# A change to a kernel

A Trainium2 kernel in Tile. Each change is traced through the code before it is run; then its result is given, and at the end why.

## The inputs

From the reference program:

~~~python
D_MODEL = 2048
BATCH = 1
SEQ = 256
DEPTH = 2
DEC_BATCH = 8
DEC_SEQ = 8
PAST_LEN = 2048
PAGE_SIZE = 128
S5_WIDTH = D_MODEL // 2
S5_GROUP = 16
S5_GROUPS = S5_WIDTH // S5_GROUP
S5_STATE = 64
LRU_WIDTH = D_MODEL // 2
LRU_BLOCKS = 8
LRU_BLOCK = LRU_WIDTH // LRU_BLOCKS
CONV_WIDTH = 4
LRU_C = 8.0
RET_HEADS = 8
RET_DK = 128
RET_DV = 128
RET_WIDTH = RET_HEADS * RET_DV
RET_CHUNK = 128
ROPE_BASE = 10000.0
NORM_EPS = 1e-6
GN_EPS = 1e-5
IN_SIZES = (S5_WIDTH, S5_WIDTH, LRU_WIDTH, LRU_WIDTH, RET_HEADS * RET_DK, RET_HEADS * RET_DK,
            RET_WIDTH, RET_WIDTH, D_MODEL, D_MODEL, D_MODEL)
N_IN = sum(IN_SIZES)
kernel_name = 'hybrid_s5_rglru_retention_step'
~~~

The reference program's inputs, by name, type and shape:

~~~text
x_prompt: float32 [1, 256, 2048]
x_sample: float32 [8, 8, 2048]
state_s5_re: float32 [2, 8, 64, 64]
state_s5_im: float32 [2, 8, 64, 64]
state_lru: float32 [2, 8, 1024]
state_conv: float32 [2, 8, 3, 1024]
state_ret: float32 [2, 8, 8, 128, 128]
norm_g: float32 [2, 2048]
w_in: float32 [2, 2048, 14336]
s5_lambda_re: float32 [2, 64, 64]
s5_lambda_im: float32 [2, 64, 64]
s5_log_dt: float32 [2, 64]
s5_b_re: float32 [2, 64, 64, 16]
s5_b_im: float32 [2, 64, 64, 16]
s5_c_re: float32 [2, 64, 16, 64]
s5_c_im: float32 [2, 64, 16, 64]
s5_d: float32 [2, 1024]
s5_w_glu: float32 [2, 1024, 1024]
s5_b_glu: float32 [2, 1024]
lru_conv_w: float32 [2, 4, 1024]
lru_conv_b: float32 [2, 1024]
lru_w_a: float32 [2, 8, 128, 128]
lru_b_a: float32 [2, 1024]
lru_w_x: float32 [2, 8, 128, 128]
lru_b_x: float32 [2, 1024]
lru_lambda: float32 [2, 1024]
ret_gn_g: float32 [2, 1024]
w_branch_s5: float32 [2, 1024, 2048]
w_branch_lru: float32 [2, 1024, 2048]
w_branch_ret: float32 [2, 1024, 2048]
w_out: float32 [2, 2048, 2048]
final_norm_g: float32 [2048]
~~~

## The kernel

This version passes the check below. Parts that the changes do not touch are left out, as marked.

~~~python
import math
from contextlib import ExitStack
import numpy as np
import concourse.bass as bass
import concourse.bacc as bacc
import concourse.tile as tile
from concourse import mybir
from concourse.bass_utils import run_bass_kernel_spmd
F32 = mybir.dt.float32
F32R = mybir.dt.float32r
I32 = mybir.dt.int32
AF = mybir.ActivationFunctionType
OP = mybir.AluOpType
PSUM = bass.MemoryType.PSUM
DRAM = bass.MemoryType.DRAM
DEPTH, D, W = 2, 2048, 1024
SEQ, NB, NS, PAST = 256, 8, 8, 2048
# ... lines 18 to 27 stand in the diff
PV = dict(norm=0, s5d=16, bglu=24, convw=32, convb=64, ba=72, bx=80, lam=88, gn=96, fin=104)
NPV = 120
INPUTS = ['x_prompt', 'x_sample', 'state_s5_re', 'state_s5_im', 'state_lru', 'state_conv', 'state_ret',
# ... lines 31 to 34 left out
OUTPUTS = [('y_prompt', (1, SEQ, D)), ('y_sample', (NB, NS, D)),
# ... lines 36 to 39 left out
K_ZP, K_ZS, K_GP, K_G2, K_MC, K_MB, K_VM = 0, 16, 24, 56, 88, 90, 92
NK = 100
def shape_constants():
    f = np.float32
    half = DK // 2
# ... lines 45 to 49 left out
    lg = np.log1p(-np.exp2(-5.0 - np.arange(HEADS)))
# ... lines 51 to 54 left out
    sm = np.zeros((128, NK))
# ... lines 56 to 58 left out
    for h in range(HEADS):
# ... lines 60 to 66 left out
        for s in range(4):
            v = 1.0 if s < 2 else g
            sm[:, K_GP + 4 * h + s] = v
            sm[:, K_G2 + 4 * h + s] = v * v
    for t in range(2):
        sm[:, K_MC + t] = ((p // 16) % 2 == t)
        sm[:, K_MB + t] = (p // 64 == t)
# ... lines 74 to 88 stand in the diff
    def add(self, o, a, b):
        self.tt(o, a, b, OP.add)
# ... lines 91 to 118 stand in the diff
        return self.pvv.tile(shape, dt, name=name, tag="v")
    def rt(self, shape, dt=F32, name="rt"):
        return self.pr.tile(shape, dt, name=name, tag="r")
    def ps(self, name="ps"):
        return self.pside.tile([128, 512], F32, name=name, tag="s")
# ... lines 124 to 141 left out
    def rsqrt_vec(self, out, v, t):
        self.ts(out.bitcast(I32), v.bitcast(I32), 1, OP.logical_shift_right)
        self.ts(out.bitcast(I32), out.bitcast(I32), -1.0, OP.mult, 1597463007.0, OP.add)
        for _ in range(3):
            self.mul(t, out, out)
            self.stt(t, t, -0.5, v, OP.mult, OP.mult)
            self.stt(out, t, 1.5, out, OP.add, OP.mult)
    def constants(self):
        nc, I = self.nc, self.I
# ... lines 151 to 172 stand in the diff
        self.ts(t, p[:, :NPV], 1.0, OP.mult)
        self.pv[l] = t
    def pcol(self, l, key, i):
        c = PV[key] + i
        return self.pv[l][:, c:c + 1]
    def norm_begin(self):
        self.acc = self.vt([128, T], name="acc")
        self.nacc = 0
    def norm_feed(self, k, x32, g):
        xh = self.pxg.tile([128, T], F32R, name="xh", tag=f"xh{k}")
        xl = self.pxg.tile([128, T], F32R, name="xl", tag=f"xl{k}")
        self.copy(xh, x32, scale=g)
        self.stt(xl, x32, g, xh.bitcast(F32), OP.mult, OP.subtract)
        self.xh[k], self.xl[k] = xh, xl
        self.sumsq(x32)
    def sumsq(self, x32):
        if self.nacc == 0:
            self.act(self.acc, x32, AF.Square)
        else:
            sq = self.vt([128, T], name="sq")
# ... lines 193 to 195 left out
    def norm_end(self):
        yield
        p = self.ps()
        self.nc.tensor.matmul(p[:, :T], self.ones, self.acc, start=True, stop=True)
        v = self.vt([128, T])
        t = self.vt([128, T])
        self.ts(v, p[:, :T], 1.0 / D, OP.mult, EPS, OP.add)
        self.rstd = self.pl.tile([128, T], F32, name="rstd", tag="rstd")
# ... lines 204 to 240 stand in the diff
        nxt = [0]
        def col(n=1):
# ... lines 243 to 252 stand in the diff
            b = self.wt([128, 32, 16], name="s5b")
            nc.sync.dma_start(b, I[nm][l].rearrange("(q g) p c -> (g p) q c", g=2))
            B.append(b)
# ... lines 256 to 297 left out
        lamr = self.pl.tile([128, 32], F32, name="lamr", tag="lamr")
        lami = self.pl.tile([128, 32, 2], F32, name="lami", tag="lami")
# ... lines 300 to 302 left out
        self.lamr, self.lami = lamr, lami
        nr, ni = col(), lami[:, :, 1]
        self.ts(nr, lamr, -1.0, OP.add)
        den, t2, cre, cim = col(), col(), col(), col()
# ... lines 307 to 312 left out
        self.add(cre, cre, t2)
        self.mul(cre, cre, den)
        yield
        self.mul(cim, ni, lr0)
# ... lines 317 to 334 stand in the diff
        ct = self.pct.tile([128, 2, 32, 32], F32, name="ct", tag="ct")
        self.ct = ct
        for i, nm in enumerate(('s5_c_re', 's5_c_im')):
# ... lines 338 to 420 stand in the diff
        t2 = self.pcs.tile(sh, F32, name="cs2", tag="cs2")
        g.tensor_tensor(t1, old, lr, op=OP.mult)
        g.tensor_tensor(t2, self.swap(old), li, op=OP.mult)
        g.tensor_tensor(t1, t1, new, op=OP.add)
        g.tensor_tensor(new, t1, t2, op=OP.add)
    def swap(self, a):
        ap = [list(d) for d in a.ap]
        off = a.offset + ap[2][0]
# ... lines 429 to 521 stand in the diff
        self.GH = self.ph.tile([128, 2, 8, T], F32R, name="GH", tag="H")
        for j in range(4):
            self.spawn(self.s5_gelu_pair(j))
# ... lines 525 to 535 left out
        self.act(q, q, AF.Sigmoid, scale=2.0 * math.sqrt(2.0 / math.pi))
# ... lines 537 to 551 left out
    def lru_setup(self, l):
        nc, I = self.nc, self.I
        t = self.pl.tile([128, 20, 8], F32, name="lt", tag="lt")
        lam = self.pv[l][:, PV['lam']:PV['lam'] + 8]
        cs = [t[:, i] for i in range(20)]
        na, e, s, z, q = cs[5:10]
        self.ts(na, lam, -1.0, OP.mult)
        self.tt(na, na, lam, OP.min)
        yield from self.exp_vec(e, na, cs[0:5])
        self.ts(s, e, 2.0, OP.add)
        nc.vector.reciprocal(s, s)
        self.mul(s, s, e)
        self.mul(z, s, s)
        self.ts(q, z, 1.0 / 17, OP.mult)
        for k in (15, 13, 11, 9, 7, 5, 3):
            self.stt(q, q, 1.0 / k, z, OP.add, OP.mult)
        yield
        self.stt(q, q, 1.0, s, OP.add, OP.mult)
# ... lines 570 to 576 stand in the diff
        self.lst = self.pl.tile([128, 8, 36], F32, name="lst", tag="lst")
        yield 2
        p = self.ps()
        for k in range(8):
            nc.tensor.transpose(p[:, k * 32:(k + 1) * 32], r[:, k * 128:(k + 1) * 128], self.ident[:32, :32])
        yield
        self.lin = self.pl.tile([128, 8, 32], F32, name="lin", tag="lin")
        self.copy(self.lin.rearrange("p k r -> p (k r)"), p[:, :256])
# ... lines 585 to 593 stand in the diff
        for n in range(2):
            self.mul(us[:, n, :, 3:], pt[:, n, SEQ:T].rearrange("p (b s) -> p b s", s=NS),
                     self.rstd[:, SEQ:].rearrange("p (b s) -> p b s", s=NS))
# ... lines 597 to 602 left out
        for n in range(2):
            while self.lbusy >= 2:
# ... lines 605 to 610 stand in the diff
                self.stt(xc, u[:, n, k:k + CONVW], self.pcol(l, 'convw', 8 * k + b), xc, OP.mult, OP.add)
            self.copy(self.lst[:, b, 9:12], u[:, n, SEQ:SEQ + 3])
            self.copy(self.lst[:, b, 12:36].rearrange("p (b k) -> p b k", k=3), us[:, n, :, 8:11])
            self.spawn(self.lru_blk(l, b, xc, wg[:, :, n]))
            yield
# ... lines 616 to 649 stand in the diff
        self.copy(self.lst[:, b, 1:9], h[:, S0 + 7:S0 + 85:11])
        while not self.flag.get(('zl', l, j)):
# ... lines 652 to 667 left out
    def lru_out(self, l):
        nc, O = self.nc, self.O
        yield
        o = self.rt([36, W], name="lo")
        for half in range(2):
# ... lines 673 to 682 left out
    def silu_z(self, l, store, key, j, pt):
# ... lines 684 to 691 left out
        self.flag[key, l, j] = True
# ... lines 693 to 699 left out
    def ret_qk(self, l, m, which, pt):
        nc = self.nc
        raw = self.wt([128, 2, T], name="rraw")
# ... lines 703 to 721 left out
        self.ret[which, m] = a
        self.flag[which, l, m] = True
# ... lines 724 to 728 left out
        vt = self.wt([128, 2, 2, 128], name="rvt")
# ... lines 730 to 741 left out
        nc, I, O, sm = self.nc, self.I, self.O, self.sm
# ... lines 743 to 785 left out
        vt, vs = self.ret.pop(('v', m))
        po = []
# ... lines 788 to 812 left out
        v, rs, t = (vv[:, i] for i in range(3))
# ... lines 814 to 820 left out
        on = []
# ... lines 822 to 869 left out
        self.sg[j] = g
        return
        yield
    def merge(self, br, j, pt):
        g = self.sg.pop(j)
        if br == 0:
            if j % 2 == 0:
                self.mg[j // 2] = self.pmg.tile([128, 4, T], F32, name="mg", tag="mg")
# ... lines 878 to 890 left out
    def out_proj(self, l, j, pt):
        nc = self.nc
        xo = self.xo.pop(j)
# ... lines 894 to 909 left out
        self.ytok[j] = yt
# ... lines 911 to 921 left out
        self.xo[j] = x
    def finish(self):
        nc, O = self.nc, self.O
# ... lines 925 to 930 left out
        v, rs, t = (vv[:, i] for i in range(3))
# ... lines 932 to 945 left out
    def blocks(self):
        I = self.I
        for l in range(DEPTH):
# ... lines 949 to 952 left out
            def yb(kind, k):
                return self.yhl[k // 2][:, kind, k % 2]
            def inp(col, fn, *a):
# ... lines 956 to 967 stand in the diff
                yield ('call', lambda l=l, m=m: self.spawn(self.ret_heads(l, m)), ())
                yield inp(C_Q + 256 * m, self.ret_qk, l, m, 'q')
                yield inp(C_K + 256 * m, self.ret_qk, l, m, 'k')
                yield inp(C_V + 256 * m, self.ret_v, l, m)
                yield inp(C_ZR + 256 * m, self.silu_z, l, self.szr, 'zr', m)
            for j in range(4):
                yield inp(C_Z5 + 256 * j, self.silu_z, l, self.sz5, 'z5', j)
            yield ('call', lambda l=l: self.spawn(self.s5_gelu(l)), ())
            yield from self.merge_blocks(l, 1, inp, wb['ret'], yb, C_GR)
# ... lines 977 to 982 stand in the diff
                yield ('call', self.x_prefetch, (l, j))
                yield (w_out[:, 256 * j:256 * j + 256], 16, lambda kind, k: self.M[:, kind, k],
                       self.out_proj, (l, j))
    def merge_blocks(self, l, br, inp, wb, yb, cg):
# ... lines 987 to 989 left out
        for j in range(1, 8):
            yield inp(cg + 256 * j, self.gate, j)
            yield br_blk(j - 1)
        yield br_blk(7)
# ... lines 994 to 1007 stand in the diff
        for b in self.blocks():
            if b[0] == 'call':
                calls.setdefault(nblk, []).append(b[1:])
                continue
# ... lines 1012 to 1018 stand in the diff
                t = self.praw.tile([128, 4, 256], F32, name="raw", tag="raw")
                nc.sync.dma_start(t, b[0][c * 512:(c + 1) * 512, :].rearrange("(k p) n -> p k n", p=128))
                raw[i] = t
        def prep(u):
            i, h = divmod(u, 2)
            if i < len(chunks):
                hi = self.phl.tile([128, 2, 256], F32R, name="whi", tag="whi")
                lo = self.phl.tile([128, 2, 256], F32R, name="wlo", tag="wlo")
                self.split(hi, lo, raw[i][:, 2 * h:2 * h + 2])
# ... lines 1028 to 1049 stand in the diff
                for n in range(2):
                    for kk in range(2):
                        k = 4 * c + 2 * h + kk
                        xh, xl = b[2](0, k), b[2](1, k)
                        o = pt[:, n, :T]
                        cs = slice(n * 128, (n + 1) * 128)
# ... lines 1056 to 1068 stand in the diff
    def build(self):
        tc = self.tc
        with ExitStack() as st:
            def pool(name, bufs, **k):
                return st.enter_context(tc.tile_pool(name=name, bufs=bufs, **k))
# ... lines 1074 to 1077 left out
            self.pxg = pool("pxg", 1)
            self.ph = pool("ph", 1)
            self.pmg = pool("pmg", 4)
# ... lines 1081 to 1087 stand in the diff
            self.pside = pool("pside", 4, space=PSUM)
# ... lines 1089 to 1099 stand in the diff
    arrays = {n: np.ascontiguousarray(inputs[n]) for n in INPUTS}
    arrays.update(consts)
    nc = bacc.Bacc("TRN2", target_bir_lowering=False, num_devices=1, dynamic_dma_scratch_size=1024)
    I = {n: nc.dram_tensor(n, a.shape, mybir.dt.from_np(a.dtype), kind="ExternalInput").ap()
         for n, a in arrays.items()}
    O = {n: nc.dram_tensor(n, s, F32, kind="ExternalOutput").ap() for n, s in OUTPUTS}
# ... lines 1106 to 1109 left out
~~~

## The check

Each version is built for the chip and then run in the instruction-level simulator with its race detector on. The run must end, and the outputs must be finite and agree with the reference within bounds. A version can fail by a data race, a semaphore race, a deadlock, NaN or inf, wrong values, a read of memory that it has not written, or a refusal by the build. The simulator fills memory that was never written with NaN and refuses most reads of bytes that still belong to an earlier tile. Tile gives a tile its slot at its first write; tiles of one tag take their slots in the order in which the code first writes them, while other ready work may be reordered; a deadlock over slots is found when the kernel is built. The race detector takes semaphore waits and drains, with what follows from them, as order. Queue order serves between TensorE's matmuls and transposes, except in the row-tile case below; on another engine it does not order a compute instruction's write after an earlier compute instruction's read, whatever the distance. It also counts as data races, when nothing orders them, two engines on one PSUM bank and 32-partition quadrant, reads included; two matmuls from different row tiles of one tiling mode into one bank and quadrant; and two Pool instructions in which different Q7 cores both read or both write the same 16 partitions, the cores being counted from each operand's start partition. A wait on an engine's compute instruction covers its earlier compute instructions. Most reads of SBUF or PSUM bytes last written under another tensor's name are refused, padding included.

## Change 1, to the kernel above

~~~diff
--- before.py
+++ after.py
@@ -18,10 +18,12 @@
 T = SEQ + NB * NS
 HEADS, DK = 8, 128
 EPS, GN_EPS = 1e-6, 1e-5
+SLOT, BEHIND = 3.26, 99
 C_U5, C_Z5, C_UL, C_ZL, C_Q, C_K, C_V, C_ZR = (i * W for i in range(8))
 C_G5, C_GL, C_GR = 8 * W, 8 * W + D, 8 * W + 2 * D
 N_IN = 8 * W + 3 * D
-HT = 160
+HP, HC = SEQ // 2, SEQ // 2 + 1 + 5 * NB
+HN = HC - 1
 PADW = 3 + SEQ + NB * (NS + 3)
 CONVW = PADW - 3
 S0 = 3 + SEQ
@@ -74,15 +76,20 @@
     for b in range(NB):
         sm[:64, K_VM + b] = (bj == b)
     return dict(c_rope=rope, c_dm=dm.astype(f), c_dms=dms.astype(f), c_sm=sm.astype(f),
-                c_ident=np.eye(128, dtype=f)), [float(np.exp(NS * lg[h])) for h in range(HEADS)]
+                c_ident=np.eye(128, dtype=f), c_pair=np.kron(np.eye(4), np.ones((32, 32))).astype(f)), [float(np.exp(NS * lg[h])) for h in range(HEADS)]
 class Program:
     def __init__(self, nc, tc, I, O, gamma8):
         self.nc, self.tc, self.I, self.O, self.g8 = nc, tc, I, O, gamma8
         self.gens = []
         self.flag = {}
+        self.load = dict(dve=0.0, act=0.0)
+        self.table = None
         self.xh, self.xl, self.yhl, self.szl, self.szr, self.sz5 = ({} for _ in range(6))
-        self.mg, self.sg, self.ret, self.xo, self.pv, self.ytok = ({} for _ in range(6))
+        self.mg, self.sg, self.ret, self.xo, self.pv, self.ytok, self.xin = ({} for _ in range(7))
+    def dve(self, o, rate=1.04):
+        self.load['dve'] += 0.065 + rate * 1e-3 * math.prod(o.shape[1:])
     def tt(self, o, a, b, op):
+        self.dve(o)
         self.nc.vector.tensor_tensor(o, a, b, op=op)
     def mul(self, o, a, b):
         self.tt(o, a, b, OP.mult)
@@ -91,28 +98,43 @@
     def sub(self, o, a, b):
         self.tt(o, a, b, OP.subtract)
     def ts(self, o, a, s1, op0, s2=None, op1=None):
+        self.dve(o, 0.6)
         if op1 is None:
             self.nc.vector.tensor_scalar(o, a, s1, None, op0=op0)
         else:
             self.nc.vector.tensor_scalar(o, a, s1, s2, op0=op0, op1=op1)
     def stt(self, o, a, s, b, op0, op1):
+        self.dve(o)
         self.nc.vector.scalar_tensor_tensor(o, a, s, b, op0=op0, op1=op1)
     def act(self, o, a, f, **k):
+        self.load['act'] += 0.08 + 0.92e-3 * math.prod(o.shape[1:])
+        if f not in (AF.Copy, AF.Square) and f != self.table:
+            self.load['act'] += 1.3
+            self.table = f
         self.nc.scalar.activation(o, a, f, **k)
     def copy(self, o, a, **k):
-        self.nc.scalar.activation(o, a, AF.Copy, **k)
-    def spawn(self, g):
-        self.gens.append([g, 0])
+        self.act(o, a, AF.Copy, **k)
+    def spawn(self, g, late=0):
+        e = [g, 0, late]
+        self.gens.append(e)
+        self.gens.sort(key=lambda e: e[2])
+        return e
     def step(self):
+        for k in self.load:
+            self.load[k] = max(0.0, self.load[k] - SLOT)
         for e in list(self.gens):
             if e[1] > 0:
                 e[1] -= 1
                 continue
-            try:
-                r = next(e[0])
-                e[1] = (r or 1) - 1
-            except StopIteration:
-                self.gens.remove(e)
+            if max(self.load.values()) > BEHIND:
+                continue
+            self.advance(e)
+    def advance(self, e):
+        try:
+            r = next(e[0])
+            e[1] = (r or 1) - 1
+        except StopIteration:
+            self.gens.remove(e)
     def wt(self, shape, dt=F32, name="wt"):
         return self.pw.tile(shape, dt, name=name, tag="w")
     def vt(self, shape, dt=F32, name="vt"):
@@ -151,22 +173,26 @@
         pc = self.pc
         self.ident = pc.tile([128, 128], F32, name="ident")
         nc.scalar.dma_start(self.ident, I['c_ident'])
+        self.pmask = pc.tile([128, 128], F32, name="pmask")
+        nc.scalar.dma_start(self.pmask, I['c_pair'])
         self.sm = pc.tile([128, NK], F32, name="sm")
         nc.scalar.dma_start(self.sm, I['c_sm'])
         self.ones = pc.tile([128, 128], F32, name="ones")
         nc.vector.memset(self.ones, 1.0)
     def params(self, l):
         nc, I = self.nc, self.I
-        row = self.wt([NPV, 128], name="prow")
+        q = nc.sync if l else nc.scalar
+        row = self.vt([NPV, 128], name="prow")
         def ld(key, src, n):
-            nc.scalar.dma_start(row[PV[key]:PV[key] + n, :], src.rearrange("(k p) -> k p", p=128))
+            q.dma_start(row[PV[key]:PV[key] + n, :], src.rearrange("(k p) -> k p", p=128))
         ld('norm', I['norm_g'][l], 16)
         ld('fin', I['final_norm_g'], 16)
         for key, nm in (('s5d', 's5_d'), ('bglu', 's5_b_glu'), ('convb', 'lru_conv_b'), ('ba', 'lru_b_a'),
                         ('bx', 'lru_b_x'), ('lam', 'lru_lambda'), ('gn', 'ret_gn_g')):
             ld(key, I[nm][l], 8)
-        nc.scalar.dma_start(row[PV['convw']:PV['convw'] + 32, :],
+        q.dma_start(row[PV['convw']:PV['convw'] + 32, :],
                             I['lru_conv_w'][l].rearrange("k (b p) -> (k b) p", p=128))
+        yield 2
         p = self.ps()
         nc.tensor.transpose(p[:, :NPV], row, self.ident[:NPV, :NPV])
         t = self.pc.tile([128, NPV], F32, name=f"pv{l}")
@@ -204,37 +230,26 @@
         self.rsqrt_vec(self.rstd, v, t)
     def rs2(self, n=2):
         return self.rstd[:, None, :].to_broadcast([128, n, T])
-    def load_x(self):
+    def x_load(self, q):
         nc, I = self.nc, self.I
-        xp = I['x_prompt'][0].rearrange("(c p) d -> p c d", p=128)
-        xs = I['x_sample'].rearrange("b s d -> (b s) d")
-        self.norm_begin()
-        xt = {}
-        def ld(q):
-            a = self.rt([128, 2, 512], name="xin")
-            nc.sync.dma_start(a, xp[:, :, q * 512:(q + 1) * 512])
-            b = self.wt([64, 512], name="xsin")
-            nc.scalar.dma_start(b, xs[:, q * 512:(q + 1) * 512])
-            xt[q] = (a, b)
-        ld(0)
-        ld(1)
-        for k in range(16):
-            q, c = divmod(k, 4)
-            if c == 0 and q + 2 < 4:
-                ld(q + 2)
-            a, b = xt[q]
+        a = self.rt([128, 2, 512], name="xin")
+        nc.sync.dma_start(a, I['x_prompt'][0].rearrange("(c p) d -> p c d", p=128)[:, :, q * 512:(q + 1) * 512])
+        b = self.wt([64, 512], name="xsin")
+        nc.scalar.dma_start(b, I['x_sample'].rearrange("b s d -> (b s) d")[:, q * 512:(q + 1) * 512])
+        self.xin[q] = a, b
+    def x_group(self, q):
+        nc = self.nc
+        a, b = self.xin.pop(q)
+        for c in range(4):
+            k = 4 * q + c
             p = self.ps()
             for s in range(2):
                 nc.tensor.transpose(p[:, s * 128:(s + 1) * 128], a[:, s, c * 128:(c + 1) * 128], self.ident)
             nc.tensor.transpose(p[:, 256:T], b[:, c * 128:(c + 1) * 128], self.ident[:64, :64])
+            self.norm_feed(k, p[:, :T], self.pcol(0, 'norm', k))
             x32 = self.vt([128, T], name="x32")
             self.ts(x32, p[:, :T], 1.0, OP.mult)
             nc.sync.dma_start(self.xs[0][k * 128:(k + 1) * 128, :], x32)
-            if k == 0:
-                self.params(0)
-            self.norm_feed(k, x32, self.pcol(0, 'norm', k))
-        for _ in self.norm_end():
-            pass
     def s5_setup(self, l):
         nc, I = self.nc, self.I
         t = self.rt([128, 32, 32], name="s5t")
@@ -243,10 +258,10 @@
             c = nxt[0]
             nxt[0] += n
             return t[:, c] if n == 1 else t[:, c:c + n]
-        rows = self.wt([96, 128], name="s5row")
+        rows = self.vt([96, 128], name="s5row")
         nc.sync.dma_start(rows[0:32], I['s5_lambda_re'][l].rearrange("(q g) p -> q (g p)", g=2))
         nc.sync.dma_start(rows[32:64], I['s5_lambda_im'][l].rearrange("(q g) p -> q (g p)", g=2))
-        ld = self.wt([96, 2], name="s5ld")
+        ld = self.vt([96, 2], name="s5ld")
         nc.sync.dma_start(ld[64:96], I['s5_log_dt'][l].rearrange("(q g) -> q g", g=2))
         B = []
         for nm in ('s5_b_re', 's5_b_im'):
@@ -317,18 +332,30 @@
         self.mul(t2, nr, li0)
         self.sub(cim, cim, t2)
         self.mul(cim, cim, den)
-        bb = [self.wt([128, 32, 16], name=f"bb{c}") for c in range(2)]
+        l2r = self.pl.tile([128, 32], F32, name="l2r", tag="l2r")
+        l2i = self.pl.tile([128, 32, 2], F32, name="l2i", tag="l2i")
+        self.mul(l2r, lamr, lamr)
+        self.mul(t2, ni, ni)
+        self.sub(l2r, l2r, t2)
+        self.stt(l2i[:, :, 1], lamr, 2.0, ni, OP.mult, OP.mult)
+        self.ts(l2i[:, :, 0], l2i[:, :, 1], -1.0, OP.mult)
+        self.l2r, self.l2i = l2r, l2i
+        yield
+        g = nc.gpsimd
         tmp = self.wt([128, 32, 16], name="s5bt")
-        crb = cre[:, :, None].to_broadcast([128, 32, 16])
-        cib = cim[:, :, None].to_broadcast([128, 32, 16])
-        self.mul(bb[0], B[0], crb)
-        self.mul(tmp, B[1], cib)
-        self.sub(bb[0], bb[0], tmp)
-        self.mul(bb[1], B[1], crb)
-        yield
-        self.mul(tmp, B[0], cib)
-        self.add(bb[1], bb[1], tmp)
-        self.bb = bb
+        def cmul(out, xr, xi, yr, yi):
+            yr, yi = (v[:, :, None].to_broadcast([128, 32, 16]) for v in (yr, yi))
+            g.tensor_tensor(out[:, 0], xr, yr, op=OP.mult)
+            g.tensor_tensor(tmp, xi, yi, op=OP.mult)
+            g.tensor_tensor(out[:, 0], out[:, 0], tmp, op=OP.subtract)
+            g.tensor_tensor(out[:, 1], xi, yr, op=OP.mult)
+            g.tensor_tensor(tmp, xr, yi, op=OP.mult)
+            g.tensor_tensor(out[:, 1], out[:, 1], tmp, op=OP.add)
+        bb = self.rt([128, 2, 32, 16], name="bb")
+        bl = self.rt([128, 2, 32, 16], name="bl")
+        cmul(bb, B[0], B[1], cre, cim)
+        cmul(bl, bb[:, 0], bb[:, 1], lamr, ni)
+        self.bb = bl, bb
         self.flag['bb', l] = True
     def s5_ct(self, l):
         nc, I = self.nc, self.I
@@ -338,83 +365,105 @@
             c = self.wt([128, 8, 64], name="s5c")
             nc.sync.dma_start(c, I[nm][l].rearrange("(k g) c p -> (g c) k p", g=8))
             yield 2
-            ex = self.rt([128, 8, 2, 64], name="s5ce")
             for k in range(0, 8, 4):
+                ex = self.wt([128, 4, 2, 64], name="s5ce")
                 for g in range(2):
-                    self.nc.gpsimd.tensor_scalar(ex[:, k:k + 4, g], c[:, k:k + 4],
-                                                 self.sm[:, K_MC + g:K_MC + g + 1], None, op0=OP.mult)
-            yield 2
-            for k in range(0, 8, 4):
+                    nc.gpsimd.tensor_scalar(ex[:, :, g], c[:, k:k + 4], self.sm[:, K_MC + g:K_MC + g + 1], None,
+                                            op0=OP.mult)
+                yield 2
                 p = self.ps()
                 for q in range(4):
                     nc.tensor.transpose(p[:, q * 128:(q + 1) * 128],
-                                        ex[:, k + q].rearrange("a g p -> a (g p)"), self.ident)
+                                        ex[:, q].rearrange("a g p -> a (g p)"), self.ident)
                 yield
                 self.copy(ct[:, i, 4 * k:4 * k + 16].rearrange("a q c -> a (q c)"), p,
                           scale=-1.0 if i else 1.0)
                 yield
+        self.flag['ct', l] = True
     def s5_u(self, l, j, pt):
         nc = self.nc
-        u = self.wt([128, 2, T], name="u5")
-        self.mul(u, pt[:, :, :T], self.rs2())
-        yield
-        nc.sync.dma_start(self.du[j * 256:(j + 1) * 256, :].rearrange("(n p) t -> p n t", p=128), u)
+        u = self.wt([128, 2, 2, HC], name="u5")
+        self.mul(u[:, :, :, :HP], pt[:, :, :SEQ].rearrange("p n (j r) -> p n r j", r=2),
+                 self.rstd[:, :SEQ].rearrange("p (j r) -> p r j", r=2)[:, None].to_broadcast([128, 2, 2, HP]))
+        rs = self.rstd[:, SEQ:].rearrange("p (b i r) -> p r b i", b=NB, r=2)
+        for n in range(2):
+            self.mul(u[:, n, :, HP + 1:].rearrange("p r (b e) -> p r b e", e=5)[:, :, :, 0:4],
+                     pt[:, n, SEQ:T].rearrange("p (b i r) -> p r b i", b=NB, r=2), rs)
+        nc.gpsimd.memset(u[:, :, :, HP:HC:5], 0.0)
+        yield
+        nc.sync.dma_start(self.du[j * 256:(j + 1) * 256].rearrange("(n p) r c -> p n r c", p=128), u)
         yield
         self.flag['u5', l, j] = True
-    def s5_inputs(self, l, par):
+    def s5_inputs(self, l):
         nc = self.nc
-        if par == 0:
-            self.H = self.ph.tile([128, 32, 2, HT + 1], F32, name="H", tag="H")
-        for blk in range(par, 8, 2):
-            while not self.flag.get(('u5', l, blk // 2)):
+        self.H = H = self.ph.tile([128, 32, 2, HC], F32, name="H", tag="H")
+        for j in range(4):
+            while not self.flag.get(('u5', l, j)):
                 yield
-            usf = self.pmg.tile([128, 4, T], F32, name="usf", tag="mg")
-            for kind in range(4):
-                nc.sync.dma_start(usf[kind * 32:(kind + 1) * 32],
-                                  self.du[blk * 128:(blk + 1) * 128, :].rearrange("(q c) t -> c q t", c=32))
+            ust = self.wt([128, 4, HN], name="ust")
+            for a in range(2):
+                for r in range(2):
+                    src = self.du[j * 256:(j + 1) * 256, r, :HN].rearrange("(q a c) t -> a c q t", a=2, c=32)
+                    nc.sync.dma_start(ust[a * 64 + r * 32:a * 64 + r * 32 + 32], src[a])
             while not self.flag.get(('bb', l)):
                 yield
-            yield
-            ust = self.pmg.tile([128, 4, T], F32R, name="ust", tag="mg")
-            self.copy(ust, usf)
-            bst = self.rt([128, 2, 4, 4, 32], name="bst")
-            for c in range(2):
-                for g in range(2):
-                    self.ts(bst[:, c, :, 2, g * 16:(g + 1) * 16], self.bb[c][:, 4 * blk:4 * blk + 4],
-                            self.sm[:, K_MB + g:K_MB + g + 1], OP.mult)
-            yield
-            self.sub(ust[64:128], usf[64:128], ust[64:128].bitcast(F32))
-            for c in range(2):
-                self.copy(bst[:, c, :, 0].bitcast(F32R), bst[:, c, :, 2])
-            yield
-            for c in range(2):
-                self.sub(bst[:, c, :, 1].bitcast(F32R), bst[:, c, :, 2], bst[:, c, :, 0])
-            for c in range(2):
-                nc.vector.tensor_copy(bst[:, c, :, 2:4], bst[:, c, :, 0:2])
-            yield
-            w = self.py.tile([128, 2, 4, 128], F32R, name="w5", tag="y")
-            for c in range(2):
+            for blk in (2 * j, 2 * j + 1):
+                bst = self.wt([128, 2, 4, 2, 2, 16], name="bst")
+                for c in range(2):
+                    for r in range(2):
+                        for g in range(2):
+                            nc.gpsimd.tensor_scalar(bst[:, c, :, r, g], self.bb[r][:, c, 4 * blk:4 * blk + 4],
+                                                    self.sm[:, K_MB + g:K_MB + g + 1], None, op0=OP.mult)
+                yield 2
+                w = self.wt([128, 2, 2, 128], name="w5")
                 p = self.ps()
-                for q in range(4):
-                    nc.tensor.transpose(p[:, q * 128:(q + 1) * 128],
-                                        bst[:, c, q].rearrange("a k m -> a (k m)"), self.ident)
-                self.copy(w[:, c].rearrange("a q m -> a (q m)"), p)
-            yield
-            stg = self.pmg.tile([128, 4, 2, HT], F32, name="stg", tag="mg")
-            for q in range(4):
                 for c in range(2):
-                    p = self.ps()
-                    nc.tensor.matmul(p[:, :T], w[:, c, q], ust[:, q], start=True, stop=True)
-                    if c:
-                        self.copy(self.H[:, 4 * blk + q, c, 1:], p[:, :HT])
-                        self.copy(stg[:, q, c], p[:, HT:T])
-                    else:
-                        self.ts(self.H[:, 4 * blk + q, c, 1:], p[:, :HT], 1.0, OP.mult)
-                        self.ts(stg[:, q, c], p[:, HT:T], 1.0, OP.mult)
-                if q % 2:
+                    for qq in range(2):
+                        i = 2 * c + qq
+                        nc.tensor.transpose(p[:, i * 128:(i + 1) * 128],
+                                            bst[:, c, 2 * qq:2 * qq + 2].rearrange("a q r g c -> a (q r g c)"),
+                                            self.ident)
+                while not self.flag.get(('ct', l)):
                     yield
-            nc.sync.dma_start(self.ds1[:, 8 * blk:8 * blk + 8, :], stg.rearrange("p q c t -> p (q c) t"))
-            self.flag['S', l, blk] = True
+                k0 = self.vt([128, 128], name="k0")
+                pk = self.ps()
+                for c in range(2):
+                    for q in range(4):
+                        nc.tensor.matmul(pk[q * 32:(q + 1) * 32, :128],
+                                         bst[:, c, q, 1].rearrange("a g c -> a (g c)"),
+                                         self.ct[:, c, 4 * blk:4 * blk + 4].rearrange("a q c -> a (q c)"),
+                                         start=c == 0, stop=c == 1, tile_position=(0, q * 32),
+                                         skip_group_check=True)
+                yield
+                self.copy(w.rearrange("a c q m -> a (c q m)"), p)
+                self.mul(k0, pk[:, :128], self.pmask)
+                yield
+                nc.sync.dma_start(self.dk[:, blk], k0)
+                for qq in range(2):
+                    pp = []
+                    for a in range(2):
+                        p = self.ps()
+                        for c in range(2):
+                            nc.tensor.matmul(p[:, c * HN:(c + 1) * HN], w[a * 64:a * 64 + 64, c, qq],
+                                             ust[a * 64:a * 64 + 64, 2 * (blk % 2) + qq], start=True, stop=True,
+                                             skip_group_check=True)
+                        pp.append(p)
+                    yield
+                    for a in range(2):
+                        self.copy(H[:, 4 * blk + 2 * qq + a, :, 1:],
+                                  pp[a][:, :2 * HN].rearrange("p (c t) -> p c t", c=2))
+        for c, nm in enumerate(('state_s5_re', 'state_s5_im')):
+            src = self.I[nm][l].rearrange("b (q g) p -> (b q) (g p)", g=2)
+            for hf in range(2):
+                r = self.vt([128, 128], name="h0r")
+                nc.sync.dma_start(r, src[hf * 128:(hf + 1) * 128])
+                yield 2
+                p = self.ps()
+                nc.tensor.transpose(p[:, :128], r, self.ident)
+                yield
+                a = HP + 1 + 20 * hf
+                self.copy(H[:, :, c, a:a + 16:5], p[:, :128].rearrange("p (b q) -> p q b", b=4))
+        self.spawn(self.s5_chain(l))
     def cstep(self, new, old, lr, li, sh):
         g = self.nc.gpsimd
         t1 = self.pcs.tile(sh, F32, name="cs1", tag="cs1")
@@ -429,93 +478,103 @@
         ap[2][0] = -ap[2][0]
         return bass.AP(tensor=a.tensor, offset=off, ap=ap)
     def s5_chain(self, l):
-        nc = self.nc
-        while not all(self.flag.get(('S', l, b)) for b in range(8)):
-            yield
-        H, lr2 = self.H, self.lamr[:, :, None].to_broadcast([128, 32, 2])
-        for j in range(2, HT + 1):
-            self.cstep(H[:, :, :, j], H[:, :, :, j - 1], lr2, self.lami, [128, 32, 2])
-        nc.gpsimd.tensor_copy(H[:, :, :, 0], H[:, :, :, HT])
-        yield int(HT * 1.43 / 3.26) - 16
-        h0 = self.wt([128, 32, 2, NB], name="h0")
-        for c, nm in enumerate(('state_s5_re', 'state_s5_im')):
-            src = self.I[nm][l].rearrange("b (q g) p -> (b q) (g p)", g=2)
-            for hf in range(2):
-                r = self.vt([128, 128], name="h0r")
-                nc.sync.dma_start(r, src[hf * 128:(hf + 1) * 128])
+        nc, H, g = self.nc, self.H, self.nc.gpsimd
+        g.memset(H[:, :, :, 0], 0.0)
+        lr2 = self.l2r[:, :, None].to_broadcast([128, 32, 2])
+        for j in range(1, HP):
+            self.cstep(H[:, :, :, j + 1], H[:, :, :, j], lr2, self.l2i, [128, 32, 2])
+        sh = [128, 32, NB]
+        cols = H[:, :, :, HP + 1:].rearrange("p q c (b e) -> p q c b e", e=5)
+        for i in range(4):
+            for c in range(2):
+                old, oth, new = cols[:, :, c, :, i], cols[:, :, 1 - c, :, i], cols[:, :, c, :, i + 1]
+                t1 = self.vt(sh, name="cb1")
+                t2 = self.vt(sh, name="cb2")
+                self.mul(t1, old, self.l2r[:, :, None].to_broadcast(sh))
+                self.mul(t2, oth, self.l2i[:, :, c:c + 1].to_broadcast(sh))
+                self.add(t1, t1, t2)
+                self.add(new, new, t1)
                 yield 2
-                p = self.ps()
-                nc.tensor.transpose(p[:, :128], r, self.ident)
-                yield
-                self.copy(h0[:, :, c, hf * 4:hf * 4 + 4], p[:, :128].rearrange("p (b q) -> p q b", b=4))
-        yield 6
-        yield from self.s5_y(l, 0)
-        nc.sync.dma_start(H[:, :, :, 1:].rearrange("p q c t -> p (q c) t"), self.ds1)
-        for j in range(1, SEQ - HT + 1):
-            self.cstep(H[:, :, :, j], H[:, :, :, j - 1], lr2, self.lami, [128, 32, 2])
-        a = SEQ - HT + 1
-        yield 8
-        n = 0
-        for _ in self.sample_chain(H, h0, a):
-            n += 2
-            yield 2
-        yield int((SEQ - HT) * 1.43 / 3.26) - n - 2
-        yield from self.s5_y(l, 1)
-        st = [(H[:, :, c, a - 1], self.O[('s5_re_p', 's5_im_p')[c]][l, 0], 32) for c in range(2)]
+        yield int(HP * 1.43 / 3.26) - 16
+        a = HP
+        st = [(H[:, :, c, a], self.O[('s5_re_p', 's5_im_p')[c]][l, 0], 32) for c in range(2)]
         for c in range(2):
             o = self.O[('s5_re_s', 's5_im_s')[c]][l]
             for hf in range(2):
-                st.append((H[:, :, c, a + 7 + 32 * hf:a + 7 + 32 * hf + 25:8].rearrange("p q b -> p b q"),
-                           o[4 * hf:4 * hf + 4], 128))
+                b = HP + 5 + 20 * hf
+                st.append((H[:, :, c, b:b + 16:5].rearrange("p q b -> p b q"), o[4 * hf:4 * hf + 4], 128))
         for src, dst, n in st:
-            cp = self.wt([128, 128], name="so")
+            cp = self.vt([128, 128], name="so")
             if n == 32:
-                self.ts(cp[:, :32], src, 1.0, OP.mult)
+                self.copy(cp[:, :32], src)
                 dst = dst.rearrange("(q g) p -> q (g p)", g=2)
             else:
-                self.ts(cp.rearrange("p (b q) -> p b q", b=4), src, 1.0, OP.mult)
+                self.copy(cp.rearrange("p (b q) -> p b q", b=4), src)
                 dst = dst.rearrange("b (q g) p -> (b q) (g p)", g=2)
             yield
             p = self.ps()
             nc.tensor.transpose(p[:n, :128], cp[:, :n], self.ident)
-            o = self.wt([128, 128], name="so2")
+            o = self.vt([128, 128], name="so2")
             self.copy(o[:n], p[:n, :128])
             yield
             nc.sync.dma_start(dst, o[:n])
+        while not self.flag.get(('st', l, 3)):
+            yield
+        yield from self.s5_y(l)
         self.flag['s5done', l] = True
-    def sample_chain(self, H, h0, a):
-        cols = H[:, :, :, a:a + 64].rearrange("p q c (b s) -> p q c b s", s=NS)
-        sh = [128, 32, NB]
-        for s in range(NS):
-            old = h0 if s == 0 else cols[:, :, :, :, s - 1]
-            new = cols[:, :, :, :, s]
-            for c in range(2):
-                t1 = self.vt(sh, name="cb1")
-                t2 = self.vt(sh, name="cb2")
-                self.mul(t1, old[:, :, c], self.lamr[:, :, None].to_broadcast(sh))
-                self.mul(t2, old[:, :, 1 - c], self.lami[:, :, c:c + 1].to_broadcast(sh))
-                self.add(t1, t1, t2)
-                self.add(new[:, :, c], new[:, :, c], t1)
-            yield
-    def s5_y(self, l, w):
-        nc = self.nc
+    def s5_y(self, l):
+        nc, H, g = self.nc, self.H, self.nc.gpsimd
+        k0 = self.rt([128, 8, 128], name="k0a")
+        nc.sync.dma_start(k0, self.dk)
         for half in range(2):
-            def rows(d):
-                return d[half * 512:(half + 1) * 512, w * HT:(w + 1) * HT].rearrange("(n p) t -> p n t", p=128)
-            u = self.wt([128, 4, HT], name="yu")
-            nc.sync.dma_start(u, rows(self.du))
-            y = self.wt([128, 4, HT], name="yo")
-            for b in range(4):
-                blk = half * 4 + b
-                p = self.ps()
-                for c in range(2):
-                    for q in range(4):
-                        nc.tensor.matmul(p[q * 32:(q + 1) * 32, :HT], self.ct[:, c, 4 * blk + q],
-                                         self.H[:, 4 * blk + q, c, 1:], start=c == 0, stop=c == 1,
-                                         tile_position=(0, q * 32))
-                yield
-                self.stt(y[:, b], u[:, b], self.pcol(l, 's5d', blk), p[:, :HT], OP.mult, OP.add)
-            nc.sync.dma_start(rows(self.dy), y)
+            q0 = 16 * half
+            ct = self.ct[:, :, q0:q0 + 16]
+            cl = self.rt([128, 2, 16, 32], name="cl")
+            tmp = self.wt([128, 16, 32], name="clt")
+            lr = self.lamr[:, q0:q0 + 16, None].to_broadcast([128, 16, 32])
+            li = self.lami[:, q0:q0 + 16, 1:2].to_broadcast([128, 16, 32])
+            g.tensor_tensor(cl[:, 0], ct[:, 0], lr, op=OP.mult)
+            g.tensor_tensor(tmp, ct[:, 1], li, op=OP.mult)
+            g.tensor_tensor(cl[:, 0], cl[:, 0], tmp, op=OP.add)
+            g.tensor_tensor(cl[:, 1], ct[:, 1], lr, op=OP.mult)
+            g.tensor_tensor(tmp, ct[:, 0], li, op=OP.mult)
+            g.tensor_tensor(cl[:, 1], cl[:, 1], tmp, op=OP.subtract)
+            for j in (2 * half, 2 * half + 1):
+                def rows(d):
+                    return d[j * 256:(j + 1) * 256].rearrange("(n p) r c -> p n r c", p=128)
+                u = self.wt([128, 2, 2, HC], name="yu")
+                nc.sync.dma_start(u, rows(self.du))
+                yield 2
+                y = self.wt([128, 2, T], name="yo")
+                for n in range(2):
+                    blk = 2 * j + n
+                    p = self.ps()
+                    pe, po = p[:, :HN], p[:, HN:2 * HN]
+                    nc.tensor.matmul(pe, k0[:, blk], u[:, n, 0, :HN], start=True, stop=False,
+                                     skip_group_check=True)
+                    for c in range(2):
+                        for q in range(4):
+                            m = 4 * (blk % 4) + q
+                            nc.tensor.matmul(pe[q * 32:(q + 1) * 32], cl[:, c, m], H[:, q0 + m, c, :HN],
+                                             start=False, stop=c == 1, tile_position=(0, q * 32),
+                                             skip_group_check=True)
+                    for c in range(2):
+                        for q in range(4):
+                            m = 4 * (blk % 4) + q
+                            nc.tensor.matmul(po[q * 32:(q + 1) * 32], ct[:, c, m], H[:, q0 + m, c, 1:],
+                                             start=c == 0, stop=c == 1, tile_position=(0, q * 32),
+                                             skip_group_check=True)
+                    yield
+                    d = self.pcol(l, 's5d', blk)
+                    pp = p[:, :2 * HN].rearrange("p (r t) -> p r t", r=2)
+                    self.stt(y[:, n, :SEQ].rearrange("p (j r) -> p r j", r=2), u[:, n, :, :HP], d,
+                             pp[:, :, :HP], OP.mult, OP.add)
+                    for r in range(2):
+                        def smp(v):
+                            return bass.AP(tensor=v.tensor, offset=v.offset, ap=[v.ap[0], [5, NB], [1, 4]])
+                        self.stt(y[:, n, SEQ:].rearrange("p (b i r) -> p r b i", b=NB, r=2)[:, r],
+                                 smp(u[:, n, r, HP + 1:]), d, smp(pp[:, r, HP + 1:]), OP.mult, OP.add)
+                nc.sync.dma_start(self.dy[j * 256:(j + 1) * 256, :].rearrange("(n p) t -> p n t", p=128), y)
     def s5_gelu(self, l):
         while not self.flag.get(('s5done', l)):
             yield
@@ -570,7 +629,8 @@
         self.ts(cs[10], lam, -1.0, OP.mult, 0.0, OP.max)
         self.stt(cs[10], q, 2.0, cs[10], OP.mult, OP.add)
         self.ts(cs[11], cs[10], 4.0, OP.mult)
-        self.sp4 = cs[11]
+        self.ts(cs[12], cs[10], -8.0, OP.mult)
+        self.sp4, self.sp8 = cs[11], cs[12]
         r = self.rt([32, W], name="lrow")
         nc.sync.dma_start(r[0:24], I['state_conv'][l].rearrange("b k c -> (b k) c"))
         nc.sync.dma_start(r[24:32], I['state_lru'][l])
@@ -585,9 +645,6 @@
         self.flag['lru', l] = True
     def lru_u(self, l, j, pt):
         nc, I = self.nc, self.I
-        wg = self.wt([128, 2, 2, 128], name="lw")
-        nc.sync.dma_start(wg[:, 0], I['lru_w_a'][l, 2 * j:2 * j + 2].rearrange("n c d -> c n d"))
-        nc.sync.dma_start(wg[:, 1], I['lru_w_x'][l, 2 * j:2 * j + 2].rearrange("n c d -> c n d"))
         u = self.wt([128, 2, PADW], name="lu")
         self.mul(u[:, :, 3:S0], pt[:, :, :SEQ], self.rs2()[:, :, :SEQ])
         us = u[:, :, S0:].rearrange("p n (b e) -> p n b e", e=11)
@@ -605,6 +662,10 @@
                 yield
             self.lbusy += 1
             b = 2 * j + n
+            if n == 0:
+                wg = self.wt([128, 2, 2, 128], name="lw")
+                nc.sync.dma_start(wg[:, 0], I['lru_w_a'][l, b:b + 2].rearrange("n c d -> c n d"))
+                nc.sync.dma_start(wg[:, 1], I['lru_w_x'][l, b:b + 2].rearrange("n c d -> c n d"))
             xc = self.vt([128, CONVW], name="lxc")
             self.ts(xc, u[:, n, 0:CONVW], self.pcol(l, 'convw', b), OP.mult, self.pcol(l, 'convb', b), OP.add)
             for k in range(1, 4):
@@ -616,34 +677,37 @@
     def lru_blk(self, l, b, xc, wg):
         nc = self.nc
         j, n = divmod(b, 2)
+        yield
         r = self.vt([128, CONVW], name="lr")
         i = self.vt([128, CONVW], name="li")
+        e = self.vt([128, CONVW], name="le")
+        pp = []
         for k, dst, key in ((0, r, 'ba'), (1, i, 'bx')):
             p = self.ps()
             nc.tensor.matmul(p[:, :CONVW], wg[:, k], xc, start=True, stop=True)
+            pp.append((dst, p, key))
+        yield
+        for dst, p, key in pp:
             self.act(dst, p[:, :CONVW], AF.Sigmoid, bias=self.pcol(l, key, b))
+        self.mul(i, i, xc)
+        yield
+        self.act(e, r, AF.Exp, scale=self.sp8[:, b:b + 1])
         self.act(r, r, AF.Tanh, scale=self.sp4[:, b:b + 1])
+        yield
         s = self.vt([128, CONVW + 8], name="ls")
         sq = s[:, :CONVW]
         self.act(sq, r, AF.Sqrt)
         yield
-        self.mul(i, i, xc)
-        rec = xc
-        self.ts(rec, r, 1.0, OP.add)
-        nc.vector.reciprocal(rec, rec)
-        self.ts(sq, sq, 1e-18, OP.max)
-        q = self.vt([128, CONVW], name="lq")
-        nc.vector.reciprocal(q, sq)
-        self.mul(q, q, r)
-        self.add(sq, sq, q)
-        yield
-        self.mul(sq, sq, rec)
+        self.stt(e, e, 1.0, r, OP.add, OP.mult)
+        self.ts(e, e, -1.0, OP.mult, 1.0, OP.add)
+        self.stt(sq, e, 1.0, sq, OP.add, OP.mult)
         self.mul(i, i, sq)
-        self.ts(rec, rec, 2.0, OP.mult, -1.0, OP.add)
-        nc.vector.memset(rec[:, S0 - 1:S0 + 77:11], 0.0)
+        nc.vector.memset(e[:, S0 - 1:S0 + 77:11], 0.0)
         nc.vector.tensor_copy(i[:, S0 - 1:S0 + 77:11], self.lin[:, b, 24:32])
+        yield
         h = s
-        nc.vector.tensor_tensor_scan(h[:, :CONVW], rec, i, 0.0, op0=OP.mult, op1=OP.add)
+        self.dve(sq)
+        nc.vector.tensor_tensor_scan(h[:, :CONVW], e, i, 0.0, op0=OP.mult, op1=OP.add)
         self.lbusy -= 1
         yield
         self.copy(self.lst[:, b, 0:1], h[:, SEQ - 1:SEQ])
@@ -956,12 +1020,11 @@
                 return (w_in[:, col:col + 256], 16, xn, fn, a)
             yield ('call', self.layer_start, (l,))
             for j in range(4):
+                yield inp(C_UL + 256 * j, self.lru_u, l, j)
+                yield inp(C_ZL + 256 * j, self.silu_z, l, self.szl, 'zl', j)
+            yield ('call', self.s5_begin, (l,))
+            for j in range(4):
                 yield inp(C_U5 + 256 * j, self.s5_u, l, j)
-            for z, j in ((1, 0), (1, 1), (0, 0), (0, 1), (1, 2), (0, 2), (0, 3), (1, 3)):
-                if z:
-                    yield inp(C_ZL + 256 * j, self.silu_z, l, self.szl, 'zl', j)
-                else:
-                    yield inp(C_UL + 256 * j, self.lru_u, l, j)
             yield from self.merge_blocks(l, 0, inp, wb['lru'], yb, C_GL)
             yield ('call', self.ret_begin, ())
             for m in range(4):
@@ -977,6 +1040,7 @@
             for j in range(4):
                 yield (w_glu[:, 256 * j:256 * j + 256], 8, lambda kind, k: self.GH[:, kind, k],
                        self.s5_glu, (l, j))
+            yield ('call', self.next_layer, (l + 1,))
             yield from self.merge_blocks(l, 2, inp, wb['s5'], yb, C_G5)
             yield ('call', self.norm_begin, ())
             for j in range(8):
@@ -994,14 +1058,22 @@
     def layer_start(self, l):
         self.nl = self.lbusy = 0
         self.lhalf = {}
-        for g in (self.s5_setup(l), self.s5_ct(l), self.lru_setup(l), self.s5_inputs(l, 0),
-                  self.s5_inputs(l, 1), self.s5_chain(l)):
-            self.spawn(g)
-        if l + 1 < DEPTH:
-            self.spawn(self.late_params(l + 1))
-    def late_params(self, l):
-        yield 20
-        self.params(l)
+        if l == 0:
+            self.spawn(self.lru_setup(l))
+            self.spawn(self.first_setup())
+    def first_setup(self):
+        yield 18
+        self.spawn(self.s5_setup(0), 1)
+        yield 16
+        self.spawn(self.s5_ct(0), 1)
+    def s5_begin(self, l):
+        self.spawn(self.s5_inputs(l), 1)
+    def next_layer(self, l):
+        if l < DEPTH:
+            yield from self.params(l)
+            self.spawn(self.lru_setup(l), 1)
+            self.spawn(self.s5_setup(l), 1)
+            self.spawn(self.s5_ct(l), 1)
     def stream(self, ahead=3, halves=3):
         nc = self.nc
         chunks, calls, nblk = [], {}, 0
@@ -1012,7 +1084,9 @@
             for c in range(b[1] // 4):
                 chunks.append((nblk, c, b))
             nblk += 1
-        raw, hl = {}, {}
+        first = [x for p in zip(chunks[0:4], chunks[4:8]) for x in p]
+        chunks[:8] = first
+        raw, hl, pts = {}, {}, {}
         def load(i):
             if i < len(chunks):
                 _, c, b = chunks[i]
@@ -1028,22 +1102,46 @@
                 hl[u] = hi, lo
                 if h:
                     del raw[i]
-        def run(fn, a):
+        def run(fn, a, now=False):
             g = fn(*a)
-            if g is not None:
-                self.spawn(g)
-        for i in range(ahead + 1):
-            load(i)
+            if hasattr(g, '__next__'):
+                e = self.spawn(g)
+                if now:
+                    self.advance(e)
+                    e[1] += 1
+        def call(nb):
+            for fn, a in calls.pop(nb, []):
+                run(fn, a)
+        pre = self.params(0)
+        next(pre)
+        self.x_load(0)
+        load(0)
+        load(1)
+        self.x_load(1)
+        load(2)
+        load(3)
+        for _ in pre:
+            pass
+        self.norm_begin()
+        self.x_group(0)
         for u in range(halves):
             prep(u)
-        done = None
+        self.x_load(2)
+        self.x_group(1)
+        done = []
         for i, (nb, c, b) in enumerate(chunks):
-            load(i + ahead + 1)
+            if i:
+                load(i + ahead)
             if c == 0:
-                for fn, a in calls.get(nb, []):
-                    run(fn, a)
-                pt = self.pmain.tile([128, 2, 512], F32, name="pt", tag="pt")
-            nk = b[1]
+                call(nb)
+                pts[nb] = self.pmain.tile([128, 2, 512], F32, name="pt", tag="pt")
+            if i in (2, 4):
+                self.x_group(i // 2 + 1)
+                if i == 2:
+                    self.x_load(3)
+                else:
+                    self.spawn(self.norm_end())
+            nk, pt = b[1], pts[nb]
             for h in range(2):
                 prep(2 * i + h + halves)
                 hi, lo = hl.pop(2 * i + h)
@@ -1056,13 +1154,13 @@
                         nc.tensor.matmul(o, hi[:, kk, cs], xh, start=k == 0, stop=False)
                         nc.tensor.matmul(o, hi[:, kk, cs], xl, start=False, stop=False)
                         nc.tensor.matmul(o, lo[:, kk, cs], xh, start=False, stop=k == nk - 1)
-            if done:
-                run(*done)
-                done = None
+            if done and i >= done[0][0]:
+                run(*done.pop(0)[1:], now=True)
             self.step()
             if c == nk // 4 - 1:
-                done = (b[3], b[4] + (pt,))
-        run(*done)
+                done.append((max(i + 1, 8), b[3], b[4] + (pts.pop(nb),)))
+        for d in done:
+            run(*d[1:])
         while self.gens:
             self.step()
         self.finish()
@@ -1081,7 +1179,7 @@
             self.py = pool("py", 4)
             self.praw = pool("praw", 4)
             self.phl = pool("phl", 4)
-            self.pw = pool("pw", 11)
+            self.pw = pool("pw", 10)
             self.pvv = pool("pvv", 8)
             self.pr = pool("pr", 3)
             self.pmain = pool("pmain", 2, space=PSUM)
@@ -1089,11 +1187,10 @@
             dr = pool("scratch", 1, space=DRAM)
             st.enter_context(tc.manual_schedule())
             self.xs = [dr.tile([D, T], F32, name=f"xs{l}") for l in range(DEPTH)]
-            self.du = dr.tile([W, T], F32, name="du")
+            self.du = dr.tile([W, 2, HC], F32, name="du")
+            self.dk = dr.tile([128, 8, 128], F32, name="dk")
             self.dy = dr.tile([W, T], F32, name="dy")
-            self.ds1 = dr.tile([128, 64, HT], F32, name="ds1")
             self.constants()
-            self.load_x()
             self.stream()
 def kernel(**inputs):
     consts, gamma8 = shape_constants()
~~~

### Trace

1. Hunks in order.
- Constants: HP=128, HC=129+40=169, HN=168; `c_pair` is added.
- Helpers: load counters, a `late` sort key, `advance`.
- `params` becomes a generator; its row moves to tag "v".
- `load_x` splits into `x_load` (tags "r", "w") and `x_group`.
- `s5_setup` gains l2r/l2i and Pool-built bb/bl (tag "r"); rows and ld move to "v".
- `s5_ct` uses "w" and sets flag 'ct'.
- `s5_u` writes even/odd planes; `du` becomes [W,2,HC].
- `s5_inputs`, `s5_chain` and `s5_y` are rewritten around column pairs; `dk` is new, `ds1` is gone.
- `lru_blk` has new algebra, and the wg load moves.
- Block order, layer setup and `stream` (first eight chunks interleaved) change; pw goes from 11 to 10.

2. Is every column of `u` written in `s5_u`? The first mul covers 0..127 of both planes. `HP+1:` is 129..168, as (b,e=5) with e 0..3: 129..132, 134..137, up to 164..167. The memset `HP:HC:5` covers 128,133,...,168, nine columns. All 169 are covered. The muls have three free dimensions at most, since the sample one loops over n. The DMA waits for both engines' writes.

3. Layout of `ust`. Row = q·64+a·32+c within 256 rows; partition = a·64+r·32+c. The transposed bst is (q r g c), so partition q·64+r·32+(g c). `w[a*64:a*64+64,c,qq]` meets `ust[...,2*(blk%2)+qq]`, giving H row 4blk+2qq+a. For blk=3, qq=1, a=1: ust q=3, source row 3·64+32=224 = 128+3·32. These agree. r=0 uses `self.bb[0]`=bl (ΛB) and r=1 uses bb: even input times ΛB plus odd times B, as required.

4. PSUM in `s5_inputs`. The a=0 and a=1 matmuls are different row tiles. Do they share a bank? `p = self.ps()` sits inside the a loop, so the banks differ. Each c has start and stop in one matmul at columns 0..167 and 168..335; the second start clears only bits, and nothing adds to the first afterwards. `pk` uses K=128 with column tiles in four quadrants: c=0 starts each and c=1 adds in the same quadrant. This holds.

5. H columns. Input index t lands at t+1, so 1..168 are written, and column 0 is set by `g.memset(H[:, :, :, 0], 0.0)`. The Pool chain runs j=1 (column 2), j=64 (column 65) and j=127 (column 128). Column 1 needs no step because H0=0. The initial sample state goes to `a:a+16:5`, 129,134,139,144 and then 149..164, after the input copies in code order. Sample steps i=0..3 write 130+5b..133+5b. The final prompt state is column 128 and sample states are at 133+5b (`b = HP + 5 + 20 * hf`). The indices are right, and nothing unwritten is read.

6. Algebra. l2r=lr²−li² and l2i[1]=2·lr·li, with the negative in slot 0, matching `swap` and the `1 - c` operand. ct holds Cr and −Ci. cl0=Cr·lr−Ci·li and cl1=−Ci·lr−Cr·li, the coefficients of Re(CΛh). k0 is ΣBᵀct with in on partitions and out on columns, valid as lhsT; `pmask` removes cross-q blocks, and the K_MB and K_MC masks separate the pair inside.

7. `s5_y` accumulation. The k0 matmul with start=True clears the bank in all four quadrants and sets columns 0..167. The cl matmuls add there with start=False. The po starts then clear bits quadrant by quadrant, but pe receives no more adds; the Trainium skill's PSUM page says first_mm clears bits and not data. For po, c=0 overwrites and c=1 adds per quadrant. The smp AP's last index is 129+35+3=167, in range for both u and pp. The stt has one PSUM tensor input, which is legal.

8. `lru_blk`. With t=tanh(4sp·r), exp(−8sp·r)=(1−t)/(1+t)=a. Then (a+1)t=1−a, and 1 minus that is a. sqrt(t)(1+a)=2sqrt(t)/(1+t)=sqrt(1−a²). Exp reads r before Tanh overwrites it. Both are ACT operations, with Tile placing the semaphores. sp8 is cs[12], written in `lru_setup`.

9. Tag "v", bufs 8. xc now dies at `self.mul(i, i, xc)`. Two staggered blocks: A at Sqrt holds r,i,e,s while B holds r,i,e, 7 in total; one step later A holds i,e,s and B four, again 7. rows and ld join at about step 19, when lru_u(2) has not yet begun at 20. The tail of `lru_blk` is left out, so the exact count stays open.

10. Tag "r", bufs 3. xin: 0,1, then 1,2, then 3 beside lrow. s5t, bb and bl make three at most, since the first write of bl follows the last use of s5t. bb and bl live through the inputs with room for `lo`. In `s5_y`, k0a plus one cl makes two. This fits.

11. Weight chunks. Load at i is i+3, and raws i+1..i+3 are live, three of four. Chunk order is blk0c0, blk1c0, blk0c1 and so on. i=0,1 need k 0..3; i=2,3 need 4..7; i=4,5 need 8..11 (x_group(2) at i=2); i=6,7 need 12..15 (x_group(3) at i=4). norm_end runs at step 5, so rstd exists before i=8.

12. `pmain`, bufs 2. pts[0] and pts[1] are live up to i=8 and 9. At i=8 the matmuls into pts[2] are written in code before `run(*done.pop(0)[1:], now=True)` reads pt0. Also, prep(20) needs the whi/wlo slot of unit 16, read by those same matmuls. Can this close a cycle? If emission were strictly in order, it would. By the stated rule a tile takes its slot at first write and other ready work may move ahead. The lru_u mul needs only pt0, rstd and a "w" slot, all available, so it can free pt0 first. The body of `split` is not printed, so this remains the weakest place.

13. Flags. 'bb' and 'ct' are set by setup and s5_ct. ('st', l, 3) has no setter in printed lines; the retention bodies are left out. H and GH share one slot: GH comes after s5done, and H of layer 1 comes after glu. `dk` is written by eight DMAs before k0a reads it, under the same tensor.

14. Space. H grows 41216→43264 (+2048), pmask +512, l2r/l2i +384; pw drops one slot of 2784. The net is about +160 bytes with one buffer in pl. The total cannot be formed.

15. Weighing. Arithmetic, indices, PSUM bits and initialisation all close. The riskiest access is the write to the third `pt` at i=8, released by lru_u's mul through `run(..., now=True)`. Under the stated reordering it goes through; a slot deadlock at build is the main alternative. The forecast is a pass with moderate confidence.

Verdict before the run: it passes the check (chance of passing: 60 in 100).

### Result

The version deadlocked.

~~~text
DeadlockException: Deadlock detected!
Tile pt_732 (needed by I-737, InstMatmult from kernel.py::1154) is waiting for a slot of tag 'pt' (without tag= or offset=, a tile's tag is its name) of pool 'pmain' (bufs=2); all of that tag's slots are held by pt_275, pt_325.
Tile whi_749 (needed by I-751, InstActivation from kernel.py::114) is waiting for a slot of tag 'whi' (without tag= or offset=, a tile's tag is its name) of pool 'phl' (bufs=4); all of that tag's slots are held by whi_678, whi_698, whi_714, whi_733.
If the tiles on a line above must be live at the same time, raise bufs= for their tag or give some of them another tag.
  line 1203, in kernel: with tile.TileContext(nc) as tc:
~~~

## Trying a fix

Step 12 found this cycle. pt_732 is pts[2]; pt_275 and pt_325 are pts[0] and pts[1]. I-737 is unit 16's matmul, and whi_749 is prep(20), written before the read of pt_275. `max(i + 1, 8)` postpones that read; it must precede chunk 8.

~~~diff
--- before.py
+++ after.py
@@ -1159,5 +1159,5 @@
             self.step()
             if c == nk // 4 - 1:
-                done.append((max(i + 1, 8), b[3], b[4] + (pts.pop(nb),)))
+                done.append((i + 1, b[3], b[4] + (pts.pop(nb),)))
         for d in done:
             run(*d[1:])
~~~

Block 0 ends at i=6, so lru_u reads pts[0] after chunk 7, ahead of prep and matmuls of chunk 8; rstd exists since step 5. Block 1 follows at i=8, four chunks before its slot is wanted. Later blocks keep i+1. No tile is added. Remaining risk lies in faults the build hid: counts of tags v and w with left-out bodies, and a race in the rewritten scan. Chance of passing: 70 in 100.

The patched version deadlocked.

~~~text
DeadlockException: Deadlock detected!
Tile le_1230 (needed by I-1328, InstActivation from kernel.py::114) is waiting for a slot of tag 'v' of pool 'pvv' (bufs=8); all of that tag's slots are held by le_1180, li_1179, li_1229, lr_1178, lr_1228, ls_1326, s5ld_1278, s5row_1275.
Tile raw_1426 (needed by I-1427, InstDMACopy from kernel.py::1094) is waiting for a slot of tag 'raw' (without tag= or offset=, a tile's tag is its name) of pool 'praw' (bufs=4); all of that tag's slots are held by raw_1235, raw_1284, raw_1330, raw_1373.
If the tiles on a line above must be live at the same time, raise bufs= for their tag or give some of them another tag.
  line 1203, in kernel: with tile.TileContext(nc) as tc:
~~~

### A second try, on top of the first

The pt_732 cycle is gone; one it hid now shows. The first line's eight 'v' slots are lr_1178, li_1179, le_1180 and ls_1326 of one lru_blk, lr_1228 and li_1229 of the next, and s5row_1275 with s5ld_1278. The first block wrote its Sqrt; I-1328 is likely the second's Exp, written before `self.stt(e, e, 1.0, r, OP.add, OP.mult)`, the first block's last use of lr_1178. Two blocks need seven slots, so `rows` and `ld`, moved to 'v' by the change, make nine. The raw_1426 line likely follows, since prep uses the blocked ACT queue. One slot must go. Tag 'w' lost a slot and a larger 'v' costs space; `ld` fits as two extra columns of the `rows` tile, narrower than a 'v' slot.

~~~diff
--- before.py
+++ after.py
@@ -259,8 +259,8 @@
             nxt[0] += n
             return t[:, c] if n == 1 else t[:, c:c + n]
-        rows = self.vt([96, 128], name="s5row")
+        rl = self.vt([96, 130], name="s5row")
+        rows, ld = rl[:, :128], rl[:, 128:]
         nc.sync.dma_start(rows[0:32], I['s5_lambda_re'][l].rearrange("(q g) p -> q (g p)", g=2))
         nc.sync.dma_start(rows[32:64], I['s5_lambda_im'][l].rearrange("(q g) p -> q (g p)", g=2))
-        ld = self.vt([96, 2], name="s5ld")
         nc.sync.dma_start(ld[64:96], I['s5_log_dt'][l].rearrange("(q g) -> q g", g=2))
         B = []
~~~

Seven slots for the two blocks and one for rl make eight, so the second Exp gets its slot. One step later the first block's stt frees lr before the second block's Sqrt claims ls, again eight. Space is unchanged. The count has no margin if a left-out line takes a 'v' tile there. The left-out uses of rows and ld must accept slices. Further faults may hide in the rewritten S5 part and tags 'w' and 'r'. Chance of passing: 58 in 100.

The patched version passed the check.

The build orders every instruction and the check passes; the patched version was not run on a chip. Both edits cure slot cycles and neither adds a wait between engines. Given up is the separate release of `rows` and `ld`, which now share one slot until the last use of either. The count of eight has no margin, and it rests partly on left-out lines, whose use of "v" slots is known only through this pass. The second edit leaves tag "raw" as it was and the line on raw_1426 is gone, so that wait did follow from the other.

## Why change 1 failed

The first deciding rule comes from the printed stream code under `tc.manual_schedule()`: with two `pt` slots, the reader that frees a slot must not stand, in its own engine's order, behind work that waits for the matmuls needing that slot. Here that work is `prep(20)`, whose `whi` slot those matmuls release. The body of `split` is left out, so that its step for `wlo` holds up the reader's engine is inferred. Before the change each reader ran after the next block's first chunk, so two tiles sufficed.

The second rule is the same for tag "v", with eight slots: an instruction that needs a ninth live tile must not hold up, directly or through other engines, the last use that frees one. The Exp stands on the ACT queue, and the work of `prep` for the next chunks stands between it and the first block's `stt`; that this work links the two engines again rests on the left-out `split`. In `lru_blk` the first block holds four tiles once Sqrt is written. The second then holds two and asks for a third at Exp, while the first block's release waits for its next step. Seven slots carry both blocks, so the S5 setup may hold one. Before the change the two S5 tiles were in tag "w" and took none of these eight slots.

On a chip. The build stops while the instructions are being ordered, so no program exists and nothing reaches a chip.

The trace in hindsight. Step 12 found the place, then closed it with "The lru_u mul needs only pt0, rstd and a "w" slot, all available, so it can free pt0 first." That assumed that the multiply could pass everything written before it, without asking what stands ahead of it on its own engine. The printed code shows `prep(2 * i + h + halves)` before `run`, with a `wlo` tile to be filled there beside `whi`. Step 15 repeated the claim as "Under the stated reordering it goes through", though it named a slot deadlock at build as the main alternative.

Step 9 counted seven for the two blocks and saw rows and ld join at about step 19, but set against them only that "lru_u(2) has not yet begun at 20" and left the count open. Seven and two already exceed bufs=8, with no left-out line needed. The first try's forecast named tag "v" among the risks without making that sum.

To carry over. When chunks of several blocks are interleaved or a reader is postponed, count unread accumulators against bufs at the next block's first write. Then follow the reader's own engine back through every earlier instruction that waits on a slot held by the blocked one. When tiles move to another tag, add them to that tag's peak at the same step.
